# Moving the first layer's RMS-norm gain into the QKV weight split and its row factor into the projection evacuations, with the opening schedule rewritten

A Trainium2 kernel in Tile, reviewed for correctness before it was run.

## The reference

~~~python
import math
import jax, jax.numpy as jnp
from jax import lax
import numpy as np
D_MODEL = 1024
BATCH = 1
SEQ = 512
DEPTH = 2
HEAD_DIM = 64
A_GROUPS = ((128, 1), (512, 4), (2048, 16))
A_HEADS_PER_GROUP = 4
A_HEADS = A_HEADS_PER_GROUP * len(A_GROUPS)
A_WIDTH = A_HEADS * HEAD_DIM
B_HEADS = D_MODEL // HEAD_DIM
B_WIDTH = B_HEADS * HEAD_DIM
N_A = DEPTH // 2
N_B = DEPTH - N_A
D_FF = 2816
CONV_W = 3
ROPE_DIM = HEAD_DIM // 4
ROPE_THETA = 500000.0
BLK = 128
EPS = 1e-6
NEG = -1e30
kernel_name = "yoco_dilated_fox_convffn_trunk"
def rms_norm(x, g):
    x32 = x.astype(jnp.float32)
    y = x32 * lax.rsqrt(jnp.mean(x32 * x32, axis=-1, keepdims=True) + EPS)
    return (y * g.astype(jnp.float32)).astype(x.dtype)
def rope_tables(T):
    pos = jnp.arange(T, dtype=jnp.float32)
    inv = ROPE_THETA ** (-jnp.arange(0, ROPE_DIM, 2, dtype=jnp.float32) / ROPE_DIM)
    ang = pos[:, None] * inv[None, :]
    return jnp.cos(ang), jnp.sin(ang)
def apply_rope(t, cos, sin):
    half = ROPE_DIM // 2
    c = cos[None, :, None, :].astype(t.dtype)
    s = sin[None, :, None, :].astype(t.dtype)
    x1 = t[..., :half]
    x2 = t[..., half:ROPE_DIM]
    return jnp.concatenate([x1 * c - x2 * s, x2 * c + x1 * s, t[..., ROPE_DIM:]], axis=-1)
def banded_attention(q, k, v, n_back):
    N, L, H, D = q.shape
    nb = L // BLK
    qb = q.reshape(N, nb, BLK, H, D)
    kb = k.reshape(N, nb, BLK, H, D)
    vb = v.reshape(N, nb, BLK, H, D)
    def with_prev(t):
        prev = jnp.pad(t[:, :-1], ((0, 0), (1, 0), (0, 0), (0, 0), (0, 0)))
        return jnp.concatenate([prev, t], axis=2)
    kc, vc = with_prev(kb), with_prev(vb)
    s = jnp.einsum('nbqhd,nbkhd->nbhqk', qb, kc).astype(jnp.float32) * (D ** -0.5)
    rel = (jnp.arange(BLK)[:, None] + BLK) - jnp.arange(2 * BLK)[None, :]
    band = (rel >= 0) & (rel <= n_back)
    has_prev = (jnp.arange(nb)[:, None, None] > 0) | (jnp.arange(2 * BLK)[None, None, :] >= BLK)
    mask = band[None] & has_prev
    s = jnp.where(mask[None, :, None], s, NEG)
    m = jnp.max(s, axis=-1, keepdims=True)
    p = jnp.exp(s - m)
    l = jnp.sum(p, axis=-1, keepdims=True)
    o = jnp.einsum('nbhqk,nbkhd->nbqhd', (p / l).astype(v.dtype), vc)
    lse = (m + jnp.log(l))[..., 0]
    return o.reshape(N, L, H, D), lse.transpose(0, 1, 3, 2).reshape(N, L, H)
def dilated_mixer(xn, w_qkv, w_o, cos, sin):
    B, T, _ = xn.shape
    qkv = xn @ w_qkv
    q, k, v = jnp.split(qkv, 3, axis=-1)
    q = apply_rope(q.reshape(B, T, A_HEADS, HEAD_DIM), cos, sin)
    k = apply_rope(k.reshape(B, T, A_HEADS, HEAD_DIM), cos, sin)
    v = v.reshape(B, T, A_HEADS, HEAD_DIM)
    G = A_HEADS_PER_GROUP
    outs, lses = [], []
    for g, (window, r) in enumerate(A_GROUPS):
        L = T // r
        Lp = -(-L // BLK) * BLK
        def gather(t):
            t = t[:, :, g * G:(g + 1) * G].reshape(B, L, r, G, HEAD_DIM)
            t = t.transpose(0, 2, 1, 3, 4).reshape(B * r, L, G, HEAD_DIM)
            return jnp.pad(t, ((0, 0), (0, Lp - L), (0, 0), (0, 0)))
        o, lse = banded_attention(gather(q), gather(k), gather(v), window // r)
        o = o[:, :L].reshape(B, r, L, G, HEAD_DIM).transpose(0, 2, 1, 3, 4).reshape(B, T, G, HEAD_DIM)
        lse = lse[:, :L].reshape(B, r, L, G).transpose(0, 2, 1, 3).reshape(B, T, G)
        outs.append(o)
        lses.append(lse)
    alpha = jax.nn.softmax(jnp.stack(lses, axis=0), axis=0)
    o = jnp.concatenate([outs[g] * alpha[g][..., None].astype(outs[g].dtype)
                         for g in range(len(A_GROUPS))], axis=2)
    return o.reshape(B, T, A_WIDTH) @ w_o
def fox_mixer(xn, w_q, w_o, k, v, c):
    B, T, _ = xn.shape
    q = (xn @ w_q).reshape(B, T, B_HEADS, HEAD_DIM)
    c_t = c.transpose(0, 2, 1)
    scale = HEAD_DIM ** -0.5
    outs = []
    for i in range(T // BLK):
        q0, q1 = i * BLK, (i + 1) * BLK
        s = jnp.einsum('bqhd,bkhd->bhqk', q[:, q0:q1], k[:, :q1]).astype(jnp.float32) * scale
        s = s + (c_t[:, :, q0:q1, None] - c_t[:, :, None, :q1])
        causal = jnp.arange(q0, q1)[:, None] >= jnp.arange(q1)[None, :]
        s = jnp.where(causal, s, NEG)
        p = jax.nn.softmax(s, axis=-1).astype(v.dtype)
        outs.append(jnp.einsum('bhqk,bkhd->bqhd', p, v[:, :q1]))
    o = jnp.concatenate(outs, axis=1)
    return o.reshape(B, T, B_WIDTH) @ w_o
def conv_ffn(xn, w_up, cw, cb, w_down):
    a = xn @ w_up
    T = a.shape[1]
    ap = jnp.pad(a, ((0, 0), (CONV_W - 1, 0), (0, 0)))
    a = sum(ap[:, j:j + T] * cw[j] for j in range(CONV_W)) + cb
    gate, val = jnp.split(a, 2, axis=-1)
    return (jax.nn.gelu(gate, approximate=True) * val) @ w_down
def setup_inputs(seed: int = 0) -> dict:
    key = jax.random.key(seed)
    ks = jax.random.split(key, 14)
    def nrm(k, shape, fan_in):
        return jax.random.normal(k, shape, jnp.float32) * fan_in ** -0.5
    return {
        "x": jax.random.normal(ks[0], (BATCH, SEQ, D_MODEL), jnp.float32),
        "norm_gains": 1.0 + 0.05 * jax.random.normal(ks[1], (DEPTH, 4, D_MODEL), jnp.float32),
        "w_qkv_a": nrm(ks[2], (N_A, D_MODEL, 3 * A_WIDTH), D_MODEL),
        "w_o_a": nrm(ks[3], (N_A, A_WIDTH, D_MODEL), A_WIDTH),
        "w_q_b": nrm(ks[4], (N_B, D_MODEL, B_WIDTH), D_MODEL),
        "w_o_b": nrm(ks[5], (N_B, B_WIDTH, D_MODEL), B_WIDTH),
        "kv_norm": 1.0 + 0.05 * jax.random.normal(ks[6], (D_MODEL,), jnp.float32),
        "w_kvf": nrm(ks[7], (D_MODEL, 2 * B_WIDTH + B_HEADS), D_MODEL),
        "b_f": 3.0 + 0.5 * jax.random.normal(ks[8], (B_HEADS,), jnp.float32),
        "w_up": nrm(ks[9], (DEPTH, D_MODEL, 2 * D_FF), D_MODEL),
        "conv_w": nrm(ks[10], (DEPTH, CONV_W, 2 * D_FF), CONV_W),
        "conv_b": 0.01 * jax.random.normal(ks[11], (DEPTH, 2 * D_FF), jnp.float32),
        "w_down": nrm(ks[12], (DEPTH, D_FF, D_MODEL), D_FF),
    }
def reference(x, norm_gains, w_qkv_a, w_o_a, w_q_b, w_o_b, kv_norm, w_kvf, b_f,
              w_up, conv_w, conv_b, w_down):
    B, T, _ = x.shape
    cos, sin = rope_tables(T)
    h = x
    k_sh = v_sh = c_sh = None
    for l in range(DEPTH):
        g = norm_gains[l]
        if l < N_A:
            mix = dilated_mixer(rms_norm(h, g[0]), w_qkv_a[l], w_o_a[l], cos, sin)
        else:
            if l == N_A:
                kvf = rms_norm(h, kv_norm) @ w_kvf
                k_sh = kvf[..., :B_WIDTH].reshape(B, T, B_HEADS, HEAD_DIM)
                v_sh = kvf[..., B_WIDTH:2 * B_WIDTH].reshape(B, T, B_HEADS, HEAD_DIM)
                log_f = jax.nn.log_sigmoid((kvf[..., 2 * B_WIDTH:] + b_f).astype(jnp.float32))
                c_sh = jnp.cumsum(log_f, axis=1)
            j = l - N_A
            mix = fox_mixer(rms_norm(h, g[0]), w_q_b[j], w_o_b[j], k_sh, v_sh, c_sh)
        h = h + rms_norm(mix, g[1])
        f = conv_ffn(rms_norm(h, g[2]), w_up[l], conv_w[l], conv_b[l], w_down[l])
        h = h + rms_norm(f, g[3])
    return h
_drawn_inputs = setup_inputs
def setup_inputs(seed=0):
    import zlib
    import numpy as np
    out = dict(_drawn_inputs(seed))
    spreads = {}
    factors = {'conv_b': 4.734}
    for name, (base, spread) in spreads.items():
        noise = np.random.default_rng([zlib.crc32(name.encode()), seed]).standard_normal(out[name].shape)
        drawn = base * np.exp(spread * noise) if base else spread * noise
        out[name] = __import__('jax').numpy.asarray(drawn.astype(out[name].dtype))
    for name, factor in factors.items():
        out[name] = (out[name] * factor).astype(out[name].dtype)
    return out
~~~

## The kernel before

This version passed the check below.

Parts that the change does not touch are left out, as marked.

~~~python
from contextlib import ExitStack
from itertools import chain
import concourse.bass as bass
import concourse.tile as tile
from concourse import mybir
from concourse.masks import make_identity
from concourse._compat import with_exitstack
F32 = mybir.dt.float32
F32R = mybir.dt.float32r
BF16 = mybir.dt.bfloat16
AF = mybir.ActivationFunctionType
ALU = mybir.AluOpType
D = 1024
T = 512
NB = 4
KD = D // 128
HD = 64
DFF = 2816
NF = DFF // 128
EPS = 1e-6
NEG = -1e30
BIG = 3.0e38
SEVEN = 4, 5, 7, 8, 10, 11, 13, 14, 16, 17, 19
ADDED = (6, 9, 12, 15, 18), (18, 20)
ND = NF // 2
LAST = 3
class Weights:
    def __init__(self, nc, new_raw, new_pair, pieces):
        self.nc, self.new_raw, self.new_pair, self.pieces = nc, new_raw, new_pair, pieces
        self.ahead, self.ahead_dma = 4, 2
        self.raw, self.ready, self.half_done = {}, {}, []
        self.n_dma = self.n_split = self.n_get = 0
    def load(self, n):
        while self.n_dma < min(n, len(self.pieces)):
            raw = self.new_raw(self.n_dma)
            for dst, src in self.pieces[self.n_dma](raw):
                self.nc.sync.dma_start(dst, src)
            self.raw[self.n_dma] = raw
            self.n_dma += 1
    def high(self, minus=False):
        if self.n_split < len(self.pieces):
            self.load(self.n_split + 1 + self.ahead_dma)
            raw, pair = self.raw.pop(self.n_split), self.new_pair()
            self.nc.scalar.copy(pair[:, 0], raw)
            self.half_done.append((raw, pair))
            if minus:
                self.minus()
    def minus(self):
        raw, pair = self.half_done[-1]
        self.nc.scalar.activation(pair[:, 1], raw, AF.Copy, scale=-1.0)
    def low(self):
        if self.half_done:
            raw, pair = self.half_done.pop()
            self.nc.vector.tensor_tensor(pair[:, 1], raw, pair[:, 0].bitcast(F32), ALU.subtract)
            self.ready[self.n_split] = (pair[:, 0], pair[:, 1])
            self.n_split += 1
    def take(self, k):
        self.load(self.n_split + k + self.ahead_dma)
        raws = [self.raw.pop(self.n_split + i) for i in range(k)]
        self.n_split += k
        return raws
    def low_added(self):
        if self.half_done:
            raw, pair = self.half_done.pop()
            self.nc.gpsimd.dma_start(pair[:, 1], raw, accum_op=ALU.add)
            self.ready[self.n_split] = (pair[:, 0], pair[:, 1])
            self.n_split += 1
    def high_added(self):
        self.high(True)
        self.low_added()
    def split(self, n):
        while self.n_split < min(n, len(self.pieces)):
            self.high()
            self.low()
    def get(self):
        self.n_get += 1
        self.split(self.n_get + self.ahead - 1)
        return self.ready.pop(self.n_get - 1)
@with_exitstack
def trunk_kernel(ctx, tc, x, norm_gains, w_qkv_a, w_o_a, w_q_b, w_o_b, kv_norm, w_kvf, b_f,
                 w_up, conv_w, conv_b, w_down, rope, out):
    nc = tc.nc
    act, dve, pool, pe, sp = nc.scalar, nc.vector, nc.gpsimd, nc.tensor, nc.sync
    cst = ctx.enter_context(tc.tile_pool(name="cst", bufs=1))
    p8 = ctx.enter_context(tc.tile_pool(name="p8", bufs=16))
    p4 = ctx.enter_context(tc.tile_pool(name="p4", bufs=10))
    p2 = ctx.enter_context(tc.tile_pool(name="p2", bufs=8))
    sml = ctx.enter_context(tc.tile_pool(name="sml", bufs=6))
    psp = ctx.enter_context(tc.tile_pool(name="psp", bufs=8, space=bass.MemoryType.PSUM))
    def t8(shape, dt=F32, name="t8"):
        return p8.tile(shape, dt, tag="t8", name=name)
    def t4(shape, dt=F32, name="t4"):
        return p4.tile(shape, dt, tag="t4", name=name)
    def t2(shape, dt=F32, name="t2"):
        return p2.tile(shape, dt, tag="t2", name=name)
    def bank(shape, name="bank"):
        return psp.tile(shape, F32, tag="ps", name=name)
    def small(n, name):
        return sml.tile([128, n], F32, tag=name, name=name)
    xv, outv = x[0], out[0]
    def cols(w, k0, nk, c0, nc_):
        return w[k0 * 128:(k0 + nk) * 128, c0:c0 + nc_].rearrange("(k p) c -> p k c", p=128)
    wqkv = w_qkv_a[0]
    pieces = []
    def add(f):
        pieces.append(f)
    for g in range(3):
        for s in range(4):
            def f(raw, g=g, s=s):
                v = raw.rearrange("p (k c) -> p k c", k=2)
                return [(v[:, :, 0:256], cols(wqkv, 2 * s, 2, g * 256, 256)),
                        (v[:, :, 256:512], cols(wqkv, 2 * s, 2, 768 + g * 256, 256))]
            add(f)
        if g == 0:
            for s in range(2):
                add(lambda raw, s=s: [(raw.rearrange("p (k c) -> p k c", k=4),
                                       cols(wqkv, 4 * s, 4, 1536, 256))])
    for s in range(4):
        add(lambda raw, s=s: [(raw.rearrange("p (k c) -> p k c", k=2), cols(wqkv, 2 * s, 2, 1792, 512))])
    def add_rows(w, chunks):
        for kc in chunks:
            add(lambda raw, kc=kc: [(raw, w[kc * 128:(kc + 1) * 128, :])])
    def add_cols(w, c):
        add(lambda raw, c=c: [(raw.rearrange("p (k c) -> p k c", k=8), cols(w, 0, 8, c, 128))])
    dT = [tc.dram_tile([ND, 128, 2048], F32, name=f"dT{l}") for l in range(2)]
    def add_ffn(l):
        for c in range(NF):
            add_cols(w_up[l], c * 128)
            add_cols(w_up[l], DFF + c * 128)
        for j in range(ND):
            add(lambda raw, j=j: [(raw[:, 0:512], w_down[l][j * 256:j * 256 + 128, 0:512]),
                                  (raw[:, 512:1024], dT[l][j, :, 0:512])])
            add(lambda raw, j=j: [(raw, dT[l][j, :, 512:1536])])
        add_rows(w_down[l], range(1, NF, 2))
    add_rows(w_o_a[0], range(6))
    add_ffn(0)
    for hf in range(2):
        for s in range(4):
            add(lambda raw, hf=hf, s=s: [(raw.rearrange("p (k c) -> p k c", k=2),
                                          cols(w_kvf, 2 * s, 2, 1024 + hf * 512, 512))])
            if hf == 1 and s == 0:
                add_cols(w_q_b[0], 0)
# ... lines 143 to 150 left out
    def new_raw(n):
        if n >= 6:
            return t4([128, 1024], name="wraw")
        if n % 2 == 0:
            early.append(t8([128, 2, 1024], name="wearly"))
        return early[-1][:, n % 2]
    W = Weights(nc, new_raw, lambda: t8([128, 2, 1024], F32R, name="w"), pieces)
    ctx.enter_context(tc.manual_schedule())
    h = cst.tile([128, NB, D], F32, name="h")
    def load_x(b):
        sp.dma_start(h[:, b, :], xv[b * 128:(b + 1) * 128, :])
    def load_gain(src, name):
        t = t4([128, D], name=name)
        sp.dma_start(t, bass.AP(tensor=src.tensor, offset=src.offset, ap=[[0, 128], [1, D]]))
        return t
    eps_t = cst.tile([128, 1], F32, name="eps_t")
    dve.memset(eps_t, EPS)
    g_row = t4([1, D], name="g_row")
    sp.dma_start(g_row, norm_gains[0:1, 0, :])
    ones = sml.tile([1, 128], F32R, tag="ones", name="ones", bufs=1)
    dve.memset(ones.bitcast(F32), 1.0)
    zero = t2([128, 512], BF16, name="zero")
    dve.memset(zero, 0.0)
    warm = bank([128, 512], name="warm")
    def warm_up(n):
        for i in range(n):
            pe.matmul(warm, zero[:, 0:128], zero, start=True, stop=True)
    load_x(0)
    W.load(3)
    load_x(1)
    W.load(4)
    load_x(2)
    rp = t4([128, 8, 32], name="rope")
    sp.dma_start(rp, rope)
    load_x(3)
    act.activation(sml.tile([128, 1], F32, tag="sd", name="warm"), eps_t, AF.Sqrt)
    ident = cst.tile([128, 128], F32, name="ident")
    make_identity(nc, ident)
    gr = t4([1, D], F32R, name="gain_h"), t4([1, D], F32R, name="gain_l")
    dve.tensor_copy(gr[0], g_row)
    dve.tensor_tensor(gr[1], g_row, gr[0].bitcast(F32), ALU.subtract)
    gain0 = [bank([128, 512], name="gain00") for _ in range(2)]
    warm_up(4)
    for part in range(2):
        for i in range(2):
            pe.matmul(gain0[i], ones, gr[part][:, i * 512:(i + 1) * 512], start=part == 0, stop=part == 1)
    warm_up(4)
    mask0 = cst.tile([128, 256], F32, name="mask0")
    mask2 = cst.tile([128, 128], F32, name="mask2")
    pool.memset(mask0, 0.0)
    pool.affine_select(mask0[:, 0:128], mask0[:, 0:128], pattern=[[1, 128]], compare_op=ALU.is_ge,
                       fill=NEG, base=0, channel_multiplier=-1)
    pool.affine_select(mask0[:, 128:256], mask0[:, 128:256], pattern=[[-1, 128]], compare_op=ALU.is_ge,
                       fill=NEG, base=0, channel_multiplier=1)
    same = cst.tile([128, 4], F32, name="same")
    def mm3(o, ah, al, bh, bl, first, last, shared=False):
        pe.matmul(o, ah, bh, start=first, stop=False, skip_group_check=shared)
        pe.matmul(o, ah, bl, start=False, stop=False, skip_group_check=shared)
        pe.matmul(o, al, bh, start=False, stop=last, skip_group_check=shared)
    def rstd_h(b, between=None):
        ss = small(1, "s1")
        junk = t2([128, D], BF16, name="junk")
        act.activation(junk, h[:, b, :], AF.Square, scale=1.0 / 32, accum_out=ss)
        sd = small(1, "sd")
        act.activation(sd, ss, AF.Sqrt, bias=eps_t)
        if between is not None:
            between()
        r = small(1, "rs")
        dve.reciprocal(r, sd)
        return r
    def rstd_shared(b):
        ss, s2 = small(1, "s1"), small(1, "vr")
        junk, junk2 = (t2([128, 512], BF16, name="junk") for _ in range(2))
        act.activation(junk, h[:, b, 0:512], AF.Square, scale=1.0 / 32, accum_out=ss)
        dve.scalar_tensor_tensor(junk2, h[:, b, 512:1024], 1.0 / 1024, h[:, b, 512:1024], ALU.mult, ALU.mult,
                                 accum_out=s2)
        dve.tensor_scalar(s2, s2, EPS, None, ALU.add)
        sd, r = small(1, "sd"), small(1, "rs")
        act.activation(sd, ss, AF.Sqrt, bias=s2)
        dve.reciprocal(r, sd)
        return r
    H2 = (slice(0, 512), slice(512, 1024))
    def normed(b, r, gain):
        xn = t4([128, D], name="xn")
        for s, g in zip(H2, gain):
            dve.scalar_tensor_tensor(xn[:, s], h[:, b, s], r, g, ALU.mult, ALU.mult)
        return xn
    def by_half(gain):
        return [gain[:, s] for s in H2]
    class Mix:
        def __init__(self, gain):
            self.gain, self.st = gain, {}
        def half(self, b, n, hf, o):
            self.part(b, n, o, H2[hf], n == 1)
        def part(self, b, n, o, s, last):
            if n == 0:
                self.st[b] = (small(2, "ss"), t4([128, D], name="mix"), small(1, "sd"), small(1, "vr"))
            ss, m, sd, v = self.st[b]
            junk = t2([128, 512], BF16, name="junk")
            act.activation(junk[:, :s.stop - s.start], o, AF.Square, scale=1.0 / 32, accum_out=ss[:, n % 2:n % 2 + 1])
            if last:
                act.activation(sd, ss[:, n % 2:n % 2 + 1], AF.Sqrt, bias=v)
            elif n == 0:
                dve.tensor_scalar(v, ss[:, 0:1], EPS, None, ALU.add)
            else:
                dve.tensor_tensor(v, v, ss[:, n % 2:n % 2 + 1], ALU.add)
            dve.tensor_tensor(m[:, s], o, self.gain[:, s], ALU.mult)
        def add(self, b, parts=(slice(0, D),), done=None):
            _, m, sd, _ = self.st.pop(b)
            r = small(1, "rs")
            dve.reciprocal(r, sd)
            for s in parts:
                dve.scalar_tensor_tensor(h[:, b, s], m[:, s], r, h[:, b, s], ALU.mult, ALU.add)
                if done is not None:
                    done(s)
    def new_xT(name):
        hi = [t8([128, 4, T], F32R, name=f"{name}h{i}") for i in range(2)]
        lo = [t8([128, 4, T], F32R, name=f"{name}l{i}") for i in range(2)]
        return hi, lo
    def transpose_in(b, xn, xT, between=None):
        pts = []
        for i in range(2):
            pt = bank([128, 4, 128], name="xt_ps")
            for k in range(4):
                pe.transpose(pt[:, k, :], xn[:, (4 * i + k) * 128:(4 * i + k + 1) * 128], ident)
            pts.append(pt)
        s = slice(b * 128, b * 128 + 128)
        for i, pt in enumerate(pts):
            if i and between is not None:
                between()
            hi, lo = xT[0][i], xT[1][i]
            act.copy(hi[:, :, s], pt)
            dve.tensor_tensor(lo[:, :, s], pt, hi[:, :, s].bitcast(F32), ALU.subtract)
    def xs(xT, kc, s):
        return xT[0][kc // 4][:, kc % 4, s], xT[1][kc // 4][:, kc % 4, s]
    def feat_mm(w, xT, o, s):
        wh, wl = (t.rearrange("p (k c) -> p k c", k=8) for t in w)
        for kc in range(KD):
            bh, bl = xs(xT, kc, s)
            mm3(o[:, s], wh[:, kc, :], wl[:, kc, :], bh, bl, kc == 0, kc == KD - 1)
    ALL, LO, HI = slice(0, 512), slice(0, 256), slice(256, 512)
    class Proj:
        def __init__(self, KC, R, get_act):
            self.KC, self.R, self.get_act = KC, R, get_act
            self.w, self.banks, self.done = {}, {}, set()
        def weight(self, kc):
            while len(self.w) <= kc:
                self.w[len(self.w)] = W.get()
            return self.w[kc]
        def step(self, kc, b, hf):
            ah, al = self.get_act(kc)
            w = self.weight(kc)
            s = slice(b * 128, b * 128 + 128)
            if kc == 0:
                self.banks[b, hf] = bank([128, 512], name="acc")
# ... lines 306 to 357 left out
    class SharedBoundary(Boundary):
# ... lines 359 to 377 left out
        def transpose(self, b, later=None):
# ... lines 379 to 397 left out
            for i, pt in enumerate(pts):
                act.copy(self.nT[i][:, :, s], pt)
        def second(self, xT, kc):
            n, g = self.nT[kc // 4][:, kc % 4, :], self.gains[:, 8 + kc:9 + kc]
            hi, lo = xs(xT, kc, ALL)
            act.activation(hi, n, AF.Identity, scale=g)
            dve.scalar_tensor_tensor(lo, n, g, hi.bitcast(F32), ALU.mult, ALU.subtract)
    class Final:
# ... lines 406 to 411 left out
        def half(self, i, n, hf, o):
            self.mix.half(self.order[i], n, hf, o)
            if n:
                self.out(self.order[i])
        def part(self, b, n, o, c0):
            self.mix.part(b, n, o, slice(c0, c0 + o.shape[-1]), n == 2)
            if n == 2:
# ... lines 419 to 439 left out
    def conv_columns(rows):
# ... lines 441 to 443 left out
        cp = sml.tile([128, 4, 44], F32, tag="conv", name="conv", bufs=1)
# ... lines 445 to 474 left out
    def ffn(l, bd, cp, nxt, ahead):
        hD = tc.dram_tile([NF, 128, T], F32, name="hD")
        sD = tc.dram_tile([ND, 128, 256], F32, name="sD")
        hc = {}
        def taps(c, banks, between=None):
            bb = t4([128, 2, T], name="bb")
            for s, ch in ((0, c), (1, NF + c)):
# ... lines 482 to 498 left out
        def glu(c, bb):
            act.activation(bb[:, 0, :], bb[:, 0, :], AF.Gelu_apprx_tanh)
            gated.append((c, bb))
        def post(c, banks, between=None):
            product()
            glu(c, taps(c, banks, between))
        xT = None
        XA, XB = [], []
# ... lines 507 to 523 left out
        halves, rest, late = {}, {}, []
        def split_pair(pair, src, n=1024):
            act.copy(pair[:, 0, :n], src)
            yield
            dve.tensor_tensor(pair[:, 1, :n], src, pair[:, 0, :n].bitcast(F32), ALU.subtract)
        def add_low(w, raw):
            act.activation(w[:, 1], raw, AF.Copy, scale=-1.0)
            pool.dma_start(w[:, 1], raw, accum_op=ALU.add)
        def sub_low(w, raw, n=1024):
            dve.tensor_tensor(w[:, 1, :n], raw, w[:, 0, :n].bitcast(F32), ALU.subtract)
        def weights_a(c):
# ... lines 535 to 585 left out
        H = slice(0, 512), slice(512, 1024)
# ... lines 587 to 641 left out
        def combine_one(bp):
# ... lines 643 to 649 left out
            dve.tensor_tensor(d, d, u3, ALU.add)
        def p_11(j, bp, part=slice(0, 512)):
            product_of(db[bp, 0][:, part], two[j][0], 1, two[j][1], part, bp)
        def p_21(j, bp):
# ... lines 654 to 730 left out
        def half_mm(o, w, x, s, start):
            for k in range(4):
                mm3(o, w[:, 0, k, :], w[:, 1, k, :], x[0][:, k, s], x[1][:, k, s], start and k == 0, k == 3, True)
        def up(w, o, kcs):
            wh, wl = (t.rearrange("p (k c) -> p k c", k=8) for t in w)
            for kc in kcs:
# ... lines 737 to 752 left out
        for c in range(2, NF):
# ... lines 754 to 758 left out
            if c in SEVEN:
# ... lines 760 to 797 left out
                if c + 1 in SEVEN:
                    begun = ([bank([128, T], name="up") for _ in range(2)],
                             *(t2([128, 256], name="csum") for _ in range(2)))
                    b1, b3 = (o[:, LO] for o in begun[0])
                    prod(b1, "A11", x11, True, halves[c + 1])
                    act.copy(begun[1], b1)
                    prod(b3, "S3", (*XA, HI), True, halves[c + 1])
                else:
                    begun = W.get(), bank([128, T], name="up")
                    up(*begun, range(4))
                prod(o2, "S4", x22)
# ... lines 809 to 811 left out
                if c + 1 in SEVEN:
                    late.pop()()
                    dve.tensor_tensor(begun[2], b3, begun[1], ALU.add)
                else:
                    next(steps, None)
                dve.tensor_tensor(o2, o2, s1, ALU.add)
            else:
                banks = [bank([128, T], name="up") for _ in range(1 if begun else 2)]
                if begun:
                    w, first = begun
                    banks = [first, *banks]
                for s in range(2):
                    if s == 0 and begun:
                        up(*begun, range(4, KD))
                        begun = None
                    else:
                        up(W.get(), banks[s], range(KD))
                    if s == 0 and before:
                        product()
# ... lines 831 to 839 left out
            if c + 1 not in SEVEN or c + 2 in SEVEN:
                run(steps)
            before = c, banks
            if c == NF - 3:
                pair_sums(0)
        post(*before, lambda: pair_lows(1))
        pair_highs(2)
        pair_sums(3)
        pair_lows(2)
        product()
        pool.dma_start(hD[NF - 1], hc.pop(NF - 1))
        down(nxt, ahead)
        W.ahead = 4
    st0 = sml.tile([128, 4, 8], F32, tag="st0", name="st0", bufs=1)
    st = sml.tile([128, 3, 4, 8], F32, tag="st", name="st", bufs=1)
    xT = new_xT("xa")
    xP = new_xT("xp")
    xn = {}
    def by_fourth(a, spec="p k (l r) -> p k r l"):
        return a.rearrange(spec, r=4)
    def reorder(*blocks):
        for i in range(2):
            for b in blocks:
                for part in range(2):
                    src = by_fourth(xT[part][i][:, :, b * 128:b * 128 + 128])
                    dst = xP[part][i].rearrange("p k (r l) -> p k r l", r=4)[:, :, :, b * 32:b * 32 + 32]
                    pool.tensor_copy(dst, src.bitcast(F32))
    def ax(g, b, kc):
        return xs(xP if g else xT, kc, slice(b * 128, b * 128 + 128))
    qks, qkT, PT, V = {}, {}, {}, {}
    def qk_post(g, b, o):
        if b == 0:
            qks[g] = t8([128, 4, 8, HD], name=f"qk{g}")
        qk = qks[g][:, b]
        act.copy(qk.rearrange("p a d -> p (a d)"), o)
        tu = t2([128, 2, 8, 16], name="tu")
        rb = 4 * min(g, 1) + b
        c2 = rp[:, rb, None, 0:16].to_broadcast([128, 8, 16])
        s_lo = rp[:, rb, None, 16:24].to_broadcast([128, 8, 8])
        s_hi = rp[:, rb, None, 24:32].to_broadcast([128, 8, 8])
        pool.tensor_tensor(tu[:, 0], qk[:, :, 0:16], c2, ALU.mult)
        pool.tensor_tensor(tu[:, 1, :, 0:8], qk[:, :, 8:16], s_lo, ALU.mult)
        pool.tensor_tensor(tu[:, 1, :, 8:16], qk[:, :, 0:8], s_hi, ALU.mult)
        pool.tensor_tensor(qk[:, :, 0:16], tu[:, 0], tu[:, 1], ALU.add)
    def qk_transpose(g, b):
        qk = qks[g][:, b].rearrange("p a d -> p (a d)")
        o = bank([128, 4, 128], name="qkT_ps")
        for i in range(4):
            pe.transpose(o[:, i, :], qk[:, i * 128:(i + 1) * 128], ident)
        if b == 0:
            qkT[g] = t8([128, 4, 4, 128], name=f"qkT{g}")
        dve.tensor_copy(qkT[g][:, b], o)
    P = {}
    def softmax(g, b, hd, s, mask, p):
        keep = st[:, g, b] if g else st0[:, b]
        dve.tensor_tensor_reduce(p, s, mask, -0.125, BIG, ALU.add, ALU.min, keep[:, hd:hd + 1])
        act.activation(p, p, AF.Exp, bias=keep[:, hd:hd + 1], scale=-1.0, accum_out=keep[:, 4 + hd:5 + hd])
    def scores(g, b):
        q = qkT[g]
# ... lines 899 to 901 left out
        for hh in range(2):
            hs_ = slice(64 * hh, 64 * hh + 64)
            o = bank([128, 2, n], name="s_ps")
            for pr in range(2):
                if g == 0:
                    ov = o[:, pr, k0 * 128:].rearrange("p (k c) -> p k c", c=128)
                    pe.matmul(ov, q[hs_, b, pr, :], q[hs_, b - 1 + k0:b + 1, 2 + pr, :], start=True, stop=True)
                else:
                    pe.matmul(o[:, pr, :], q[hs_, b, pr, :], q[hs_, b, 2 + pr, :], start=True, stop=True)
            if g == 0 or hh == 0:
                p = t2([128, 512 // n, n], name="p")
                P[g, b, hh] = p
            for pr in range(2):
# ... lines 915 to 919 left out
    def p_transpose(g, b):
        if b == 0:
            PT[g] = [t8([128, 4, 4, 128], name=f"PT{g}_{i}") for i in range(2 if g == 0 else 1)]
        for pr in range(len(PT[g])):
            p = P.pop((g, b, pr))
            o = bank([128, 4, 128], name="pT_ps")
            js = [0, 1, 2, 3] if (g or b) else [1, 3]
            pf = p.rearrange("p a c -> p (a c)")
            for j in js:
                pe.transpose(o[:, j, :], pf[:, j * 128:(j + 1) * 128], ident)
            if len(js) == 4:
                act.copy(PT[g][pr][:, b], o)
            else:
                for j in js:
                    act.copy(PT[g][pr][:, b, j], o[:, j, :])
    sd = tc.dram_tile([T, 8], F32, name="sd")
    def stat_out():
        sp.dma_start(sd.rearrange("(b p) c -> p b c", p=128), st0)
    def stat_in():
        sp.dma_start(st[:, 0], sd.rearrange("(l r) c -> l r c", r=4))
    fac = {}
    def factors():
        m, l = st[:, :, :, 0:4], st[:, :, :, 4:8]
        mn = sml.tile([128, 4, 4], F32, tag="f_mn", name="f_mn", bufs=1)
        f = sml.tile([128, 3, 4, 4], F32, tag="f_f", name="f_f", bufs=1)
        w = sml.tile([128, 3, 4, 4], F32, tag="f_w", name="f_w", bufs=1)
        dve.tensor_tensor(mn, m[:, 0], m[:, 1], ALU.min)
        dve.tensor_tensor(mn, mn, m[:, 2], ALU.min)
        dve.tensor_tensor(f, mn[:, None].to_broadcast([128, 3, 4, 4]), m, ALU.subtract)
        act.activation(f, f, AF.Exp)
        dve.tensor_tensor(w, l, f, ALU.mult)
        dve.tensor_tensor(mn, w[:, 0], w[:, 1], ALU.add)
        dve.tensor_tensor(mn, mn, w[:, 2], ALU.add)
        dve.reciprocal(mn, mn)
        dve.tensor_tensor(f, f, mn[:, None].to_broadcast([128, 3, 4, 4]), ALU.mult)
        for g in range(3):
            fac[g] = t4([128, 4, 4, HD], name="fac")
            (pool.tensor_copy if g else dve.tensor_copy)(fac[g], f[:, g, :, :, None].to_broadcast([128, 4, 4, HD]))
    ow = {}
    def pv(g, pr):
        o = bank([128, T], name="o_ps")
        for b in range(4):
            for hh in range(2):
                hd = 2 * pr + hh
                ov = o[64 * hh:64 * hh + 64, b * 128:(b + 1) * 128]
                vs = slice(hd * 64, hd * 64 + 64)
                if g == 0:
                    ks = [0, 1] if b else [1]
                    for k in ks:
                        pe.matmul(ov, V[g][:, b - 1 + k, vs], PT[g][hh][:, b, 2 * pr + k, :],
                                  start=k == ks[0], stop=k == 1)
                else:
                    pe.matmul(ov, V[g][:, b, vs], PT[g][0][:, b, 2 * hh + pr, :], start=True, stop=True)
        ow[g, pr] = t = t2([128, T], name="ow")
        if g == 0:
            act.copy(t, o)
        else:
            act.copy(t.rearrange("p (l r) -> p r l", r=4), o.rearrange("p (r l) -> p r l", r=4))
    OT = {}
    def weigh(g, pr):
        fb = bank([128, 4, 128], name="f_ps")
        for r in range(4):
            pe.transpose(fb[:, r, :], fac[g][:, r, 2 * pr:2 * pr + 2, :].rearrange("p h d -> p (h d)"), ident)
        t = ow[g, pr].rearrange("p (l r) -> p r l", r=4)
        dve.tensor_tensor(t, t, fb, ALU.mult)
    def combine(g, pr):
        t = ow.pop((g, pr))
        if pr == 0:
            OT[g] = t8([128, 2, 2, T], F32R, name=f"OT{g}")
        act.copy(OT[g][:, 0, pr, :], t)
        dve.tensor_tensor(OT[g][:, 1, pr, :], t, OT[g][:, 0, pr, :].bitcast(F32), ALU.subtract)
    def v_proj0(between):
        banks = []
        ws = [[t.rearrange("p (k c) -> p k c", k=4) for t in W.get()] for _ in range(2)]
        for b in range(4):
            if b % 2 == 0:
                banks.append(bank([128, 2, 256], name="v_ps"))
            for kc in range(KD):
                wh, wl = ws[kc // 4]
                ah, al = ax(0, b, kc)
                mm3(banks[b // 2][:, b % 2, :], ah, al, wh[:, kc % 4, :], wl[:, kc % 4, :],
                    kc == 0, kc == KD - 1)
            if b == 1:
                V[0] = t4([128, 4, 256], name="V0")
            if b % 2:
                act.copy(V[0][:, b - 1:b + 1, :], banks[b // 2])
                for f in between[b // 2]:
                    f()
    def later(f, *a):
        return lambda: f(*a)
    L = later
    W.ahead = 1
    ws, qk_banks = {}, {}
    def norm0(b):
        xn[b] = normed(b, rstd_h(b), gain0)
    def transpose0(b, between=None):
        transpose_in(b, xn.pop(b), xT, between)
    def qk0(b, *pieces):
        if b not in qk_banks:
            qk_banks[b] = bank([128, T], name="qk_ps")
        for s in pieces:
            if s not in ws:
                ws[s] = [t.rearrange("p (k c) -> p k c", k=2) for t in W.get()]
            wh, wl = ws[s]
            for k in range(2):
                kc = 2 * s + k
                ah, al = ax(0, b, kc)
                mm3(qk_banks[b], ah, al, wh[:, k, :], wl[:, k, :], kc == 0, kc == KD - 1)
    xn[0] = normed(0, rstd_shared(0), gain0)
    W.split(1)
    transpose0(0, L(W.split, 2))
    qk0(0, 0)
    W.high()
    r1 = rstd_h(1, W.low)
    qk0(0, 1)
    W.high()
    xn[1] = normed(1, r1, gain0)
    W.low()
    qk0(0, 2)
    transpose0(1)
    qk0(0, 3)
    norm0(2)
    qk_post(0, 0, qk_banks[0])
    qk0(1, 0, 1, 2)
    transpose0(2)
    dve.tensor_reduce(same, ident.rearrange("p (a c) -> p c a", c=4), axis=mybir.AxisListType.X, op=ALU.add)
    dve.tensor_scalar(same, same, -NEG, NEG, ALU.mult, ALU.add)
    dve.tensor_tensor(mask2.rearrange("p (a c) -> p a c", c=4),
                      mask0[:, 128:256].rearrange("p (a c) -> p a c", c=4),
                      same[:, None, :].to_broadcast([128, 32, 4]), ALU.add)
    norm0(3)
    qk0(1, 3)
    qk_post(0, 1, qk_banks[1])
    reorder(0, 1)
    qk0(2, 0, 1)
    transpose0(3)
    qk0(2, 2, 3)
    W.split(5)
    qk_post(0, 2, qk_banks[2])
    qk0(3, 0, 1, 2, 3)
    W.ahead = 4
    W.split(6)
    qk_post(0, 3, qk_banks[3])
    sums = down_sums([(1, 6), (1, 7)], in_two, sp, 1, 3)
    next(sums)
    reorder(2, 3)
    def wide_proj(g, name, post, between):
        banks = [bank([128, T], name=name) for _ in range(4)]
        for s in range(4):
            w = W.get()
            wh, wl = (t.rearrange("p (k c) -> p k c", k=2) for t in w)
            for b in range(4):
                for k in range(2):
                    kc = 2 * s + k
                    ah, al = ax(g, b, kc)
                    mm3(banks[b], ah, al, wh[:, k, :], wl[:, k, :], kc == 0, kc == KD - 1)
                if s == 3:
                    post(g, b, banks[b])
            for f in between[s]:
                f()
            next(down0, None)
    def v_post(g, b, o):
        if b == 0:
            for i in (1, 2):
                V[i] = t4([128, 4, 256], name=f"V{i}")
        act.copy(V[1][:, b, :], o[:, 0:256])
        dve.tensor_copy(V[2][:, b, :], o[:, 256:512])
    down0 = down_sums([*[(0, j) for j in range(ND)], (1, 8)], in_one, sp, 1, 1)
    v_proj0([[L(qk_transpose, 0, 0), L(qk_transpose, 0, 1), L(next, down0)],
             [L(qk_transpose, 0, 2), L(qk_transpose, 0, 3), L(scores, 0, 0), L(scores, 0, 1), L(next, sums), L(next, down0)]])
    wide_proj(1, "qk_ps", qk_post, [
        [L(p_transpose, 0, 0)],
        [L(scores, 0, 2), L(scores, 0, 3), L(p_transpose, 0, 1), L(next, sums)],
        [L(p_transpose, 0, 2), L(next, sums)],
        [stat_out, L(p_transpose, 0, 3), L(next, sums)]])
    wide_proj(2, "qk_ps", qk_post, [
        [L(qk_transpose, 1, 0), L(qk_transpose, 1, 1), L(next, sums)],
        [L(qk_transpose, 1, 2), L(scores, 1, 0), L(scores, 1, 1)],
        [L(qk_transpose, 1, 3), L(p_transpose, 1, 0)],
        [L(scores, 1, 2), L(scores, 1, 3), L(p_transpose, 1, 1), stat_in]])
    W.ahead = 3
    wide_proj(1, "v_ps", v_post, [
# ... lines 1102 to 1120 left out
    rows = load_conv(0)
    grow = t2([16, 128], name="g_rows")
    sp.dma_start(grow[0:8, :], kv_norm.rearrange("(k p) -> k p", p=128))
    sp.dma_start(grow[8:16, :], norm_gains[1, 0].rearrange("(k p) -> k p", p=128))
    gcol = sml.tile([128, 16], F32, tag="gcol", name="gcol", bufs=1)
    cp = []
    def late():
        combine(2, 0)
        combine(2, 1)
        cp.append(conv_columns(rows))
        pg = bank([128, 16], name="g_ps")
        pe.transpose(pg, grow, ident[:16, :16])
        dve.tensor_copy(gcol, pg)
    bd = Boundary(load_gain(norm_gains[0, 1], "gain01"), load_gain(norm_gains[0, 2], "gain02"), "xb")
    Proj(6, 4, lambda kc: (OT[kc // 2][:, 0, kc % 2, :], OT[kc // 2][:, 1, kc % 2, :])).finish(bd, 4, late)
    wf = t2([128, 8, 16], name="wf")
    sp.dma_start(wf, w_kvf[:, 2048:2064].rearrange("(k p) c -> p k c", p=128))
    wfp = sml.tile([128, 8, 48], F32R, tag="wfp", name="wfp", bufs=1)
    dve.memset(wfp[:, :, 16:32].bitcast(F32), 0.0)
    dve.tensor_copy(wfp[:, :, 0:16], wf)
    dve.tensor_tensor(wfp[:, :, 32:48], wf, wfp[:, :, 0:16].bitcast(F32), ALU.subtract)
    bfc = sml.tile([16, 1], F32, tag="bfc", name="bfc", bufs=1)
    sp.dma_start(bfc, b_f.rearrange("(p o) -> p o", o=1))
    bd2 = SharedBoundary(load_gain(norm_gains[0, 3], "gain03"), gcol, "xk")
    ffn(0, bd, cp[0], bd2, 4)
    kst = {}
    def keys(c):
        o = bank([128, T], name="k_ps")
        feat_mm(W.get(), bd2.xT, o, ALL)
        if c % 2 == 0:
            kst[c // 2] = t8([128, 2, 2, T], F32R, name=f"kst{c // 2}")
        k = kst[c // 2][:, c % 2]
        act.copy(k[:, 0], o)
        dve.tensor_tensor(k[:, 1], o, k[:, 0].bitcast(F32), ALU.subtract)
    c8 = t2([16, T], name="c8")
    def gates():
        fo = bank([48, T], name="f_ps")
        for kc in range(KD):
            for part in range(2):
                pe.matmul(fo, wfp[:, kc, :], xs(bd2.xT, kc, ALL)[part], start=kc + part == 0,
                          stop=kc + part == KD)
        z = t2([16, T], name="z")
        act.activation(z, fo[0:16], AF.Identity, bias=bfc)
# ... lines 1164 to 1186 left out
    Vt = {}
    def values(banks, w, s, blocks):
        for b in blocks:
            for k in range(2):
# ... lines 1191 to 1267 left out
    cq = sml.tile([128, 4, 16], F32, tag="cq", name="cq", bufs=1)
# ... lines 1269 to 1297 left out
    sc = {}
    def f_scores(j, blocks):
        wide = blocks[0] >= 2
        if not wide:
# ... lines 1302 to 1375 left out
    N = len(units)
# ... lines 1377 to 1427 left out
_INS = ["x", "norm_gains", "w_qkv_a", "w_o_a", "w_q_b", "w_o_b", "kv_norm", "w_kvf", "b_f",
        "w_up", "conv_w", "conv_b", "w_down"]
_OUTS = [((1, 512, 1024), "float32")]
# ... lines 1431 to 1439 left out
def kernel(**inputs):
# ... lines 1441 to 1448 left out
    for name, a in vals:
        arrays[f"in_{name}_dram"] = a
        args.append(nc.dram_tensor(f"in_{name}_dram", a.shape, _mybir.dt.from_np(a.dtype), kind="ExternalInput").ap())
    for i, (shape, dtype) in enumerate(_OUTS):
        dt = _mybir.dt.from_np(_np.dtype(dtype))
        args.append(nc.dram_tensor(f"out_{i}_dram", shape, dt, kind="ExternalOutput").ap())
# ... lines 1455 to 1459 left out
~~~

## The change

The first mixer no longer waits for normalised activations. Raw `h` blocks are transposed and split at once. The norm gain becomes a per-partition column applied while each QKV weight piece is split into high and low parts. The per-token reciprocal RMS is applied when Q, K and V leave PSUM. The dilated groups use token order 4l+r, so their factors are obtained by a small trip through a DRAM tile. The opening projection is issued in finer K chunks, and half of the reorder copies move to the Activation engine.

~~~diff
--- before.py
+++ after.py
@@ -27,8 +27,9 @@
 class Weights:
     def __init__(self, nc, new_raw, new_pair, pieces):
         self.nc, self.new_raw, self.new_pair, self.pieces = nc, new_raw, new_pair, pieces
         self.ahead, self.ahead_dma = 4, 2
+        self.scales = {}
         self.raw, self.ready, self.half_done = {}, {}, []
         self.n_dma = self.n_split = self.n_get = 0
     def load(self, n):
         while self.n_dma < min(n, len(self.pieces)):
@@ -40,9 +41,15 @@
     def high(self, minus=False):
         if self.n_split < len(self.pieces):
             self.load(self.n_split + 1 + self.ahead_dma)
             raw, pair = self.raw.pop(self.n_split), self.new_pair()
-            self.nc.scalar.copy(pair[:, 0], raw)
+            scales = self.scales.get(self.n_split)
+            if scales is None:
+                self.nc.scalar.copy(pair[:, 0], raw)
+            else:
+                for i, g in enumerate(scales):
+                    s = slice(i * 1024 // len(scales), (i + 1) * 1024 // len(scales))
+                    self.nc.scalar.activation(pair[:, 0, s], raw[:, s], AF.Identity, scale=g)
             self.half_done.append((raw, pair))
             if minus:
                 self.minus()
     def minus(self):
@@ -50,9 +57,16 @@
         self.nc.scalar.activation(pair[:, 1], raw, AF.Copy, scale=-1.0)
     def low(self):
         if self.half_done:
             raw, pair = self.half_done.pop()
-            self.nc.vector.tensor_tensor(pair[:, 1], raw, pair[:, 0].bitcast(F32), ALU.subtract)
+            scales = self.scales.get(self.n_split)
+            if scales is None:
+                self.nc.vector.tensor_tensor(pair[:, 1], raw, pair[:, 0].bitcast(F32), ALU.subtract)
+            else:
+                for i, g in enumerate(scales):
+                    s = slice(i * 1024 // len(scales), (i + 1) * 1024 // len(scales))
+                    self.nc.vector.scalar_tensor_tensor(pair[:, 1, s], raw[:, s], g, pair[:, 0, s].bitcast(F32),
+                                                        ALU.mult, ALU.subtract)
             self.ready[self.n_split] = (pair[:, 0], pair[:, 1])
             self.n_split += 1
     def take(self, k):
         self.load(self.n_split + k + self.ahead_dma)
@@ -106,11 +120,11 @@
         pieces.append(f)
     for g in range(3):
         for s in range(4):
             def f(raw, g=g, s=s):
-                v = raw.rearrange("p (k c) -> p k c", k=2)
-                return [(v[:, :, 0:256], cols(wqkv, 2 * s, 2, g * 256, 256)),
-                        (v[:, :, 256:512], cols(wqkv, 2 * s, 2, 768 + g * 256, 256))]
+                v = raw.rearrange("p (k t c) -> p k t c", k=2, t=2)
+                src = wqkv.rearrange("(k p) (t c) -> p k t c", p=128, c=256)
+                return [(v[:, k], src[:, 2 * s + k, g:g + 4:3, :]) for k in range(2)]
             add(f)
         if g == 0:
             for s in range(2):
                 add(lambda raw, s=s: [(raw.rearrange("p (k c) -> p k c", k=4),
@@ -164,38 +178,41 @@
         sp.dma_start(t, bass.AP(tensor=src.tensor, offset=src.offset, ap=[[0, 128], [1, D]]))
         return t
     eps_t = cst.tile([128, 1], F32, name="eps_t")
     dve.memset(eps_t, EPS)
-    g_row = t4([1, D], name="g_row")
-    sp.dma_start(g_row, norm_gains[0:1, 0, :])
-    ones = sml.tile([1, 128], F32R, tag="ones", name="ones", bufs=1)
-    dve.memset(ones.bitcast(F32), 1.0)
+    g_row = sml.tile([8, 128], F32, tag="grow", name="g_row", bufs=1)
+    sp.dma_start(g_row, norm_gains[0, 0].rearrange("(k p) -> k p", p=128))
     zero = t2([128, 512], BF16, name="zero")
     dve.memset(zero, 0.0)
     warm = bank([128, 512], name="warm")
     def warm_up(n):
         for i in range(n):
             pe.matmul(warm, zero[:, 0:128], zero, start=True, stop=True)
     load_x(0)
+    W.load(2)
+    load_x(1)
     W.load(3)
-    load_x(1)
+    load_x(2)
     W.load(4)
-    load_x(2)
     rp = t4([128, 8, 32], name="rope")
     sp.dma_start(rp, rope)
     load_x(3)
     act.activation(sml.tile([128, 1], F32, tag="sd", name="warm"), eps_t, AF.Sqrt)
     ident = cst.tile([128, 128], F32, name="ident")
     make_identity(nc, ident)
-    gr = t4([1, D], F32R, name="gain_h"), t4([1, D], F32R, name="gain_l")
-    dve.tensor_copy(gr[0], g_row)
-    dve.tensor_tensor(gr[1], g_row, gr[0].bitcast(F32), ALU.subtract)
-    gain0 = [bank([128, 512], name="gain00") for _ in range(2)]
-    warm_up(4)
-    for part in range(2):
-        for i in range(2):
-            pe.matmul(gain0[i], ones, gr[part][:, i * 512:(i + 1) * 512], start=part == 0, stop=part == 1)
-    warm_up(4)
+    warm_up(3)
+    pg0 = bank([128, 8], name="g_ps")
+    pe.transpose(pg0, g_row, ident[:8, :8])
+    gcol0 = sml.tile([128, 8], F32, tag="gcol0", name="gcol0", bufs=1)
+    dve.tensor_copy(gcol0, pg0)
+    warm_up(5)
+    def columns(*ks):
+        return [gcol0[:, k:k + 1] for k in ks]
+    for s in range(4):
+        for n in (s, 6 + s, 10 + s, 14 + s):
+            W.scales[n] = columns(2 * s, 2 * s + 1)
+    for s in range(2):
+        W.scales[4 + s] = columns(*range(4 * s, 4 * s + 4))
     mask0 = cst.tile([128, 256], F32, name="mask0")
     mask2 = cst.tile([128, 128], F32, name="mask2")
     pool.memset(mask0, 0.0)
     pool.affine_select(mask0[:, 0:128], mask0[:, 0:128], pattern=[[1, 128]], compare_op=ALU.is_ge,
@@ -215,19 +232,8 @@
         act.activation(sd, ss, AF.Sqrt, bias=eps_t)
         if between is not None:
             between()
         r = small(1, "rs")
-        dve.reciprocal(r, sd)
-        return r
-    def rstd_shared(b):
-        ss, s2 = small(1, "s1"), small(1, "vr")
-        junk, junk2 = (t2([128, 512], BF16, name="junk") for _ in range(2))
-        act.activation(junk, h[:, b, 0:512], AF.Square, scale=1.0 / 32, accum_out=ss)
-        dve.scalar_tensor_tensor(junk2, h[:, b, 512:1024], 1.0 / 1024, h[:, b, 512:1024], ALU.mult, ALU.mult,
-                                 accum_out=s2)
-        dve.tensor_scalar(s2, s2, EPS, None, ALU.add)
-        sd, r = small(1, "sd"), small(1, "rs")
-        act.activation(sd, ss, AF.Sqrt, bias=s2)
         dve.reciprocal(r, sd)
         return r
     H2 = (slice(0, 512), slice(512, 1024))
     def normed(b, r, gain):
@@ -853,26 +859,39 @@
     st0 = sml.tile([128, 4, 8], F32, tag="st0", name="st0", bufs=1)
     st = sml.tile([128, 3, 4, 8], F32, tag="st", name="st", bufs=1)
     xT = new_xT("xa")
     xP = new_xT("xp")
-    xn = {}
+    rt = sml.tile([128, 2, 4], F32, tag="rt", name="rt", bufs=1)
+    rd = tc.dram_tile([T], F32, name="rd")
+    def rstd0(b):
+        ss, sd = small(1, "s1"), small(1, "sd")
+        junk = t2([128, D], BF16, name="junk")
+        act.activation(junk, h[:, b, :], AF.Square, scale=1.0 / 32, accum_out=ss)
+        act.activation(sd, ss, AF.Sqrt, bias=eps_t)
+        dve.reciprocal(rt[:, 0, b:b + 1], sd)
+    def factors_out():
+        act.dma_start(rd.rearrange("(b p) -> p b", p=128), rt[:, 0])
+    def factors_in():
+        act.dma_start(rt[:, 1], rd.rearrange("(l r) -> l r", r=4))
+    def factor(g, b):
+        return rt[:, min(g, 1), b:b + 1]
     def by_fourth(a, spec="p k (l r) -> p k r l"):
         return a.rearrange(spec, r=4)
-    def reorder(*blocks):
+    def reorder(copy, *blocks):
         for i in range(2):
             for b in blocks:
                 for part in range(2):
                     src = by_fourth(xT[part][i][:, :, b * 128:b * 128 + 128])
                     dst = xP[part][i].rearrange("p k (r l) -> p k r l", r=4)[:, :, :, b * 32:b * 32 + 32]
-                    pool.tensor_copy(dst, src.bitcast(F32))
+                    copy(dst, src.bitcast(F32))
     def ax(g, b, kc):
         return xs(xP if g else xT, kc, slice(b * 128, b * 128 + 128))
     qks, qkT, PT, V = {}, {}, {}, {}
     def qk_post(g, b, o):
         if b == 0:
             qks[g] = t8([128, 4, 8, HD], name=f"qk{g}")
         qk = qks[g][:, b]
-        act.copy(qk.rearrange("p a d -> p (a d)"), o)
+        act.activation(qk.rearrange("p a d -> p (a d)"), o, AF.Identity, scale=factor(g, b))
         tu = t2([128, 2, 8, 16], name="tu")
         rb = 4 * min(g, 1) + b
         c2 = rp[:, rb, None, 0:16].to_broadcast([128, 8, 16])
         s_lo = rp[:, rb, None, 16:24].to_broadcast([128, 8, 8])
@@ -1001,69 +1020,95 @@
                     kc == 0, kc == KD - 1)
             if b == 1:
                 V[0] = t4([128, 4, 256], name="V0")
             if b % 2:
-                act.copy(V[0][:, b - 1:b + 1, :], banks[b // 2])
+                for i in range(2):
+                    act.activation(V[0][:, b - 1 + i, :], banks[b // 2][:, i], AF.Identity, scale=factor(0, b - 1 + i))
                 for f in between[b // 2]:
                     f()
     def later(f, *a):
         return lambda: f(*a)
     L = later
     W.ahead = 1
     ws, qk_banks = {}, {}
-    def norm0(b):
-        xn[b] = normed(b, rstd_h(b), gain0)
-    def transpose0(b, between=None):
-        transpose_in(b, xn.pop(b), xT, between)
-    def qk0(b, *pieces):
+    def transposed0(b):
+        pts = []
+        for i in range(2):
+            pt = bank([128, 4, 128], name="xt_ps")
+            for k in range(4):
+                pe.transpose(pt[:, k, :], h[:, b, (4 * i + k) * 128:(4 * i + k + 1) * 128], ident)
+            pts.append(pt)
+        return pts
+    def high0(b, pts, i):
+        act.copy(xT[0][i][:, :, b * 128:b * 128 + 128], pts[i])
+    def low0(b, pts, i):
+        s = slice(b * 128, b * 128 + 128)
+        dve.tensor_tensor(xT[1][i][:, :, s], pts[i], xT[0][i][:, :, s].bitcast(F32), ALU.subtract)
+    def qk0(b, *kcs):
         if b not in qk_banks:
             qk_banks[b] = bank([128, T], name="qk_ps")
-        for s in pieces:
+        for kc in kcs:
+            s, k = kc // 2, kc % 2
             if s not in ws:
                 ws[s] = [t.rearrange("p (k c) -> p k c", k=2) for t in W.get()]
             wh, wl = ws[s]
-            for k in range(2):
-                kc = 2 * s + k
-                ah, al = ax(0, b, kc)
-                mm3(qk_banks[b], ah, al, wh[:, k, :], wl[:, k, :], kc == 0, kc == KD - 1)
-    xn[0] = normed(0, rstd_shared(0), gain0)
-    W.split(1)
-    transpose0(0, L(W.split, 2))
-    qk0(0, 0)
+            ah, al = ax(0, b, kc)
+            mm3(qk_banks[b], ah, al, wh[:, k, :], wl[:, k, :], kc == 0, kc == KD - 1)
+    def split0(b):
+        pts = transposed0(b)
+        for i in range(2):
+            high0(b, pts, i)
+            low0(b, pts, i)
+    pts = transposed0(0)
+    warm_up(2)
+    high0(0, pts, 0)
+    low0(0, pts, 0)
     W.high()
-    r1 = rstd_h(1, W.low)
-    qk0(0, 1)
+    W.low()
+    high0(0, pts, 1)
+    qk0(0, 0, 1)
     W.high()
-    xn[1] = normed(1, r1, gain0)
     W.low()
+    low0(0, pts, 1)
     qk0(0, 2)
-    transpose0(1)
+    pts = transposed0(1)
+    for i in range(2):
+        high0(1, pts, i)
+        low0(1, pts, i)
     qk0(0, 3)
-    norm0(2)
+    rstd0(0)
+    W.split(3)
+    qk0(1, 0, 1, 2, 3)
+    split0(2)
+    rstd0(1)
+    qk0(0, 4, 5)
+    W.split(4)
+    qk0(1, 4, 5)
+    split0(3)
+    qk0(0, 6, 7)
     qk_post(0, 0, qk_banks[0])
-    qk0(1, 0, 1, 2)
-    transpose0(2)
+    W.split(5)
     dve.tensor_reduce(same, ident.rearrange("p (a c) -> p c a", c=4), axis=mybir.AxisListType.X, op=ALU.add)
     dve.tensor_scalar(same, same, -NEG, NEG, ALU.mult, ALU.add)
     dve.tensor_tensor(mask2.rearrange("p (a c) -> p a c", c=4),
                       mask0[:, 128:256].rearrange("p (a c) -> p a c", c=4),
                       same[:, None, :].to_broadcast([128, 32, 4]), ALU.add)
-    norm0(3)
-    qk0(1, 3)
+    qk0(1, 6, 7)
     qk_post(0, 1, qk_banks[1])
-    reorder(0, 1)
-    qk0(2, 0, 1)
-    transpose0(3)
-    qk0(2, 2, 3)
-    W.split(5)
+    W.split(6)
+    rstd0(2)
+    rstd0(3)
+    reorder(pool.tensor_copy, 0, 1)
+    qk0(2, *range(8))
     qk_post(0, 2, qk_banks[2])
-    qk0(3, 0, 1, 2, 3)
+    factors_out()
+    qk0(3, *range(8))
     W.ahead = 4
-    W.split(6)
     qk_post(0, 3, qk_banks[3])
+    reorder(act.copy, 2, 3)
+    factors_in()
     sums = down_sums([(1, 6), (1, 7)], in_two, sp, 1, 3)
     next(sums)
-    reorder(2, 3)
     def wide_proj(g, name, post, between):
         banks = [bank([128, T], name=name) for _ in range(4)]
         for s in range(4):
             w = W.get()
@@ -1081,10 +1126,10 @@
     def v_post(g, b, o):
         if b == 0:
             for i in (1, 2):
                 V[i] = t4([128, 4, 256], name=f"V{i}")
-        act.copy(V[1][:, b, :], o[:, 0:256])
-        dve.tensor_copy(V[2][:, b, :], o[:, 256:512])
+        act.activation(V[1][:, b, :], o[:, 0:256], AF.Identity, scale=factor(1, b))
+        dve.tensor_scalar(V[2][:, b, :], o[:, 256:512], factor(2, b), None, ALU.mult)
     down0 = down_sums([*[(0, j) for j in range(ND)], (1, 8)], in_one, sp, 1, 1)
     v_proj0([[L(qk_transpose, 0, 0), L(qk_transpose, 0, 1), L(next, down0)],
              [L(qk_transpose, 0, 2), L(qk_transpose, 0, 3), L(scores, 0, 0), L(scores, 0, 1), L(next, sums), L(next, down0)]])
     wide_proj(1, "qk_ps", qk_post, [
~~~

## The check

The check is the build for the chip, then a run in the instruction-level simulator with its race detector on. The run must end, and the outputs must be finite and agree with the reference within bounds. The ways it can end:

A. it passes
B. a data race: two accesses to the same memory (SBUF, PSUM or DRAM) that nothing orders, a PSUM bank conflict among them
C. a semaphore race: a wait that different increments can meet, or an increment or clear that is not ordered with a wait and can change what the wait sees
D. deadlock or hang: instructions wait on each other for ever, whether the build finds the cycle, the simulator stops, or the run times out
E. NaN or inf turns up in an output or on the way
F. wrong values: finite, but they differ from the reference by more than the check allows
G. a read of memory that was never written or still holds another tile's data, or an access out of bounds
H. the build refuses the kernel: no space, an operand or instruction that the hardware rules do not allow, or a check of the builder such as low-precision accumulation
I. the chip stops the program with an error

## The review, before the run

**Algebra.** Q, K and V are linear in x·rstd·g, and rope is linear per token. Scaling weight rows by g and output rows by rstd is therefore exact up to rounding. All three exits carry the factor: `qk_post`, `v_proj0` and `v_post`.

**Scale indices.** Pieces run 0–3 (QK of group 0), 4–5 (V of group 0), 6–9, 10–13 and 14–17. The keys `(s, 6 + s, 10 + s, 14 + s)` take columns 2s and 2s+1 over two 512-wide halves. Keys `4 + s` take four columns over 256-wide quarters. Both match the `(k c)` layouts. `high` and `low` look up the same `n_split`, because of the two only `low` increments it.

The `minus`/`low_added` path ignores `scales`. The visible gets run ahead by `split`, which uses `high` and `low`. By the end of the group-2 QK projection, 17 pieces are split, and piece 17 follows at the second V get. Only an omitted `between` entry could send it the other way.

**Weight source.** In `src[:, 2 * s + k, g:g + 4:3, :]`, t takes g and g+3. These are columns g·256 and 768+g·256, as before.

**Factor order.** `rd[b*128+p] = rt[p,0,b]`, and reading `(l r) -> l r` gives rt[l,1,r] for token 4l+r. `xP` holds column r·128+l, so `factor(g, b)` with r=b is right for groups 1 and 2.

**Ordering of rt and rd.** All four `rstd0` calls precede `factors_out`. `factors_in` precedes the first group-1 `qk_post`. Both DMAs go through tracked tiles, like the existing `sd` trip. `rt[:, 0]` and `rt[:, 1]` do not overlap.

**Operand readiness.**
- `qk0(0, 0, 1)` and `qk0(0, 2)` read only half 0 of `xT`, which is written first.
- `low0(0, pts, 1)` comes before `qk0(0, 4, 5)`.
- Blocks 2 and 3 are split before their projections.
- `W.get` calls 1–4 find pieces 0–3 ready after `W.high`/`W.low`, `W.split(3)` and `W.split(4)`.

**PSUM banks.** At most four of eight are live: warm, `pg0` and two transposes, later two QK accumulators and two transposes. Interleaved QK groups use separate banks, so one group's start flag cannot clear another's has_written bits (the Trainium skill, "PSUM — Partial Sum Buffer"). The ACT and DVE reads of one transpose bank are ordered by the true dependency on `hi`.

**t8 slots (16).** At `reorder(pool.tensor_copy, 0, 1)` there are `xT` 4, QK pairs 4, V pairs 2, `qks` 1 and `xP` 4, or 15 in all. The third early buffer is released by `W.split(6)`. At `next(sums)` the weight state equals the old one: six pieces split and eight loaded.

**t4 and t2.** Less t4 is used than before, and t2 has no new long-lived tiles.

**SBUF space.** `grow` (512 B) replaces `ones` (512 B); `gcol0` and `rt` add about 64 B. The visible total is close to the roughly 208 KiB limit, but the increase is tiny.

**Operand forms.** Identity with a column scale, and `scalar_tensor_tensor` into F32R, already occur in `second`. The ACT reorder copy has three free dimensions, the same pattern the Pool engine used. Each DVE instruction has at most one PSUM tensor input.

**Numerics.** Raw x is about unit scale. The low part is raw·g minus the rounded high part, so the three-pass precision is kept. NaN is unlikely, since `eps_t` still enters the square root.

**Least trusted place.** `act.dma_start(rd.rearrange("(b p) -> p b", p=128), rt[:, 0])` writes a one-dimensional DRAM tile with a stride of 128 in the last dimension. The Trainium skill, "DMA: Bandwidth & Descriptors", says this lowers to one descriptor per element. That makes 512 descriptors, slow but legal. A stricter builder check would refuse it, and no other DMA in view has such a last dimension. Removing `ones` and `rstd_shared` also assumes that the omitted code does not use them.

Chances: A 76%, B 3%, C 1%, D 3%, E 1%, F 4%, G 2%, H 9%, I 1%.

Forecast: A

## The result

The version passed the check. It also gave the right result on a Trainium2 chip.

## Which parts matter

Each of these was run through the same check:

- the change without its part at lines 54 to 171 (from `self.nc.vector.tensor_tensor(pair[:, 1], raw, pair[:, 0].bitcast(F32),`) of the kernel before: was refused by the build ("AssertionError: matmul contraction dimension (K) mismatch: lhsT has 1, rhs has 8 /   line 1496, in kernel: trunk_kernel(tc, *args) /   line 199, in trunk_kernel: pe.transpose(pg0, g_row, ident[:8, :8])")

## Why

The version passed the check, so the open question is which lines keep each risky place right.

**Gain on the weights.** `high` and `low` both read `self.scales.get(self.n_split)`, and of the two only `low` then advances `n_split`. Both parts of a pair therefore use the same columns. The high part is raw·g as stored, and the low part is raw·g minus that stored value. Advancing the counter between the two would have paired the high part with the next piece's gain in the low part (not run).

**Which pieces are scaled.** The list holds group 0's QK at 0–3, its V at 4–5, and the rest at 6–17. The keys `(s, 6 + s, 10 + s, 14 + s)` and `4 + s` cover exactly these. Two columns split 1024 into halves of 512, and four split it into quarters of 256. That is one chunk of 128 input rows per column, matching the `(k c)` views. An off-by-two in these keys would have scaled rows by another chunk's gain (not run).

**The gain column.** `g_row` is now `[8, 128]`, and `pe.transpose(pg0, g_row, ident[:8, :8])` turns it into one column per chunk. The run without the part at lines 54 to 171 decides this pairing. With the old one-partition `g_row` the build stopped at that transpose, lhsT having K 1 and rhs 8. The run ended there, so it says nothing about the scaled `low` or the new weight source in the same part.

**Row factor before its use.** `qk_post(0, b)` reads `rt[:, 0, b]`. `rstd0(0)` and `rstd0(1)` stand before `qk_post(0, 0)` and `qk_post(0, 1)`, and `rstd0(2)` and `rstd0(3)` before `qk_post(0, 2)`. A `qk_post` placed ahead of its `rstd0` would have read an unwritten column (not run).

**Row factor in the dilated order.** `factors_out` stores token 128b+p, and `factors_in` reads token 4l+r into `rt[l, 1, r]`. `reorder` puts token 4l+r at column 128r+l of `xP`. Block b of groups 1 and 2 therefore needs `rt[:, 1, b]`, which `factor` returns. Using `rt[:, 0]` for all groups would give finite but wrong factors (not run). `factors_out` comes after all four `rstd0` calls, and `factors_in` before the first `qk_post` of group 1. The tiles `rt` and `rd` give Tile the dependencies between the DMAs and the engines.

**Slots of tag t8.** There are 16. When `reorder(pool.tensor_copy, 0, 1)` first writes `xP`, the holders are `xT` 4, weight pairs 6, `qks` 1 and `xP` 4, which makes 15. The three early raw buffers are already free, because `W.split(6)` stands before it.

**Accumulation.** `qk0` now interleaves chunks of blocks 0 and 1, but each block has its own tile in `qk_banks`, and the PSUM pool pads a tile to a bank. A start flag at kc 0 of one block cannot reach the other's sum.

**Halves of block 0.** `qk0` on kc 0–3 reads only half 0 of `xT`, and both copies of half 0 come first. `low0(0, pts, 1)` comes before `qk0(0, 4, 5)`.

**Not settled.** The `minus` and `low_added` path ignores `scales`. The visible gets split pieces 0–16 by `high` and `low`, and piece 17 at the second V get, unless a left-out `between` entry does it first. The pass does not prove the plain path was used there: with a scaled high part and an unscaled remainder the error might stay within bounds. No run separates the row factor, the reorder on the Activation engine or the new issue order.

## On a chip

The check as described does not say whether its race detector covers dependent pairs on one engine: the Trainium skill, "VectorE: DVE Perf Modes", reports stale reads on silicon when a per-partition statistic is the next instruction's scalar operand with no semaphore between, and `rstd0` hands the accumulator output `ss` to the next Activation instruction as its input. Here the version also gave the right result on a Trainium2 chip, while its speed is not shown.

## The review in hindsight

The forecast of A was right. The deciding steps were the piece count against the keys of `scales`, the index work "reading `(l r) -> l r` gives rt[l,1,r] for token 4l+r", and the count of 15 t8 slots after the early buffers are released. Each closed a concrete way to fail with numbers from the code.

The place named as least trusted, the `rd` store with a last-dimension step of 128, was accepted by the build and gave right values. The review had already called it legal, so the 9% on H was caution. Its worry about left-out uses of `ones` and `rstd_shared` is also closed, since the kernel built and ran.

The review did not weigh the `[8, 128]` shape of `g_row` against the 8-wide identity, which is the one coupling that a run with a part left out shows to be necessary. The shapes agree in the code, so nothing was missed that mattered to the result.

## What to carry to other kernels

When a scale moves from an operand to the weights and to the result, list every exit of the product and every piece of the weights, and check that each gets its factor once and in its own row order. Where a tile's layout changes together with its reader, check the two as one: here the transpose with `ident[:8, :8]` was refused as soon as `g_row` kept its one-partition shape. When matmul groups are interleaved, check that each has its own PSUM bank or quadrant, or that groups sharing one use disjoint columns and only the first matmul issued there has the start flag, because a first matmul clears the written-bits of the whole bank in the quadrants it touches.
